# A change to a kernel

A Trainium2 kernel in raw Bass. Each change is traced through the code before it is run; then its result is given, and at the end why.

## The inputs

From the reference program:

~~~python
D_MODEL = 1024
BATCH = 1
SEQ = 512
DEPTH = 2
CHUNK = 64
N_MIXERS = 4
Q_BLOCK = 128
EPS = 1e-6
NEG_INF = -1e30
CONV_WIDTH = 3
MLA_HEADS = 16
MLA_Q_LORA = 256
MLA_KV_LORA = 256
MLA_NOPE = 64
MLA_ROPE = 32
MLA_V = 64
ROPE_THETA = 10000.0
GMLP_BLOCK = 128
GMLP_HALF = 2 * D_MODEL
GMLP_GROUPS = 8
GMLP_GC = GMLP_HALF // GMLP_GROUPS
SWA_WINDOW = 128
WIN_CHUNKS = SWA_WINDOW // CHUNK
WIN_KEYS = WIN_CHUNKS * CHUNK
SWA_Q_HEADS = 16
SWA_KV_HEADS = 4
SWA_GROUP = SWA_Q_HEADS // SWA_KV_HEADS
SWA_HD = 64
REL_BUCKETS = 32
REL_MAX_DIST = 128
FFN_HIDDEN = ((8 * D_MODEL + 3 * 256 - 1) // (3 * 256)) * 256
kernel_name = "hybrid_chunk_causal_interleaved_trunk"
_drawn_inputs = setup_inputs
def setup_inputs(seed: int = 0) -> dict:
    key = jax.random.key(seed)
    ks = iter(jax.random.split(key, 40))
    f32 = jnp.float32
    def w(shape, fan_in):
        return jax.random.normal(next(ks), shape, f32) * fan_in ** -0.5
    def gain(shape):
        return 1.0 + 0.05 * jax.random.normal(next(ks), shape, f32)
    na, nb, ncm, nd = (n_layers_of(m) for m in range(N_MIXERS))
    d = D_MODEL
    return {
        "x": jax.random.normal(next(ks), (BATCH, SEQ, d), f32),
        "norm_mix_g": gain((DEPTH, d)),
        "norm_ffn_g": gain((DEPTH, d)),
        "ffn_w_gate": w((DEPTH, d, FFN_HIDDEN), d),
        "ffn_w_up": w((DEPTH, d, FFN_HIDDEN), d),
        "ffn_w_down": w((DEPTH, FFN_HIDDEN, d), FFN_HIDDEN),
        "final_norm_g": gain((d,)),
        "rel_bias": 0.5 * jax.random.normal(next(ks), (REL_BUCKETS, SWA_Q_HEADS), f32),
        "conv_w_in": w((na, d, 3 * d), d),
        "conv_w": w((na, CONV_WIDTH, d), CONV_WIDTH),
        "conv_w_out": w((na, d, d), d),
        "mla_w_dq": w((nb, d, MLA_Q_LORA), d),
        "mla_q_norm_g": gain((nb, MLA_Q_LORA)),
        "mla_w_uq": w((nb, MLA_Q_LORA, MLA_HEADS * (MLA_NOPE + MLA_ROPE)), MLA_Q_LORA),
        "mla_w_dkv": w((nb, d, MLA_KV_LORA + MLA_ROPE), d),
        "mla_kv_norm_g": gain((nb, MLA_KV_LORA)),
        "mla_w_ukv": w((nb, MLA_KV_LORA, MLA_HEADS * (MLA_NOPE + MLA_V)), MLA_KV_LORA),
        "mla_w_o": w((nb, MLA_HEADS * MLA_V, d), MLA_HEADS * MLA_V),
        "gmlp_w_in": w((ncm, d, 2 * GMLP_HALF), d),
        "gmlp_ln_g": gain((ncm, GMLP_HALF)),
        "gmlp_ln_b": 0.02 * jax.random.normal(next(ks), (ncm, GMLP_HALF), f32),
        "gmlp_w_s": w((ncm, GMLP_GROUPS, GMLP_BLOCK, GMLP_BLOCK), GMLP_BLOCK),
        "gmlp_b_s": gain((ncm, GMLP_GROUPS, GMLP_BLOCK)),
        "gmlp_w_out": w((ncm, GMLP_HALF, d), GMLP_HALF),
        "swa_w_qkv": w((nd, d, (SWA_Q_HEADS + 2 * SWA_KV_HEADS) * SWA_HD), d),
        "swa_sinks": jax.random.normal(next(ks), (nd, SWA_Q_HEADS), f32),
        "swa_w_o": w((nd, SWA_Q_HEADS * SWA_HD, d), SWA_Q_HEADS * SWA_HD),
    }
def setup_inputs(seed=0):
    import zlib
    import numpy as np
    out = dict(_drawn_inputs(seed))
    spreads = {}
    factors = {'mla_q_norm_g': 8.0, 'mla_kv_norm_g': 8.0}
    for name, (base, spread) in spreads.items():
        noise = np.random.default_rng([zlib.crc32(name.encode()), seed]).standard_normal(out[name].shape)
        drawn = base * np.exp(spread * noise) if base else spread * noise
        out[name] = __import__('jax').numpy.asarray(drawn.astype(out[name].dtype))
    for name, factor in factors.items():
        out[name] = (out[name] * factor).astype(out[name].dtype)
    return out
~~~

## The kernel

This version passes the check below. Parts that the changes do not touch are left out, as marked.

~~~python
from contextlib import ExitStack
import concourse.bass as bass
from concourse import mybir
F32 = mybir.dt.float32
F32R = mybir.dt.float32r
ACT = mybir.ActivationFunctionType
ALU = mybir.AluOpType
ds = bass.ds
P = 128
EPS = 1e-6
X_BANK, X_BANKS = 3, 4
STAT_BANK = 7
OPS = 7
X_OF = [0, 1, 2, 3, 5, 4, 6]
def make_plan():
    shape = {
# ... lines 17 to 24 left out
        "last": (6, 1, [0, 1, 2, 3, 0, 1], 4, [2, 3, 0, 1]),
    }
    plan = {"shape": shape, "unit0": {}, "tile0": {}, "home": []}
    slots, prev_unit, nth = [], [], []
    last, count = {}, {}
    banks = []
    for name, (ub, n, unit_slots, tb, tile_banks) in shape.items():
        plan["unit0"][name] = len(slots)
        plan["tile0"][name] = len(banks)
        for i in range(n):
            for u in range(ub):
                s, v = unit_slots[u], len(slots)
                slots.append(s)
                prev_unit.append(last.get(s))
                count[s] = count.get(s, 0) + 1
                nth.append(count[s])
                last[s] = v
# ... lines 42 to 47 left out
    after, trigger = {}, -1
# ... lines 49 to 54 left out
def trunk_kernel(nc, w, consts, out):
    x_dram = w["x"].rearrange("b s d -> (b s) d")
    out_dram = out.rearrange("b s d -> (b s) d")
    S, D = x_dram.shape
    F = w["ffn_w_gate"].shape[2]
    DC = D // P
    FC = F // P
    TB = S // P
    HEADS, NOPE, ROPE, VD = 16, 64, 32, 64
    QK = NOPE + ROPE
    HALF = ROPE // 2
    LORA = w["mla_w_dq"].shape[2]
# ... lines 67 to 71 left out
    assert (S, D, DC, TB, LC) == (512, 1024, 8, 4, 2) and FC % 2 == 0
    plan = make_plan()
    U0, T0, shape = plan["unit0"], plan["tile0"], plan["shape"]
    quarter = [FC // 4 + (q < FC % 4) for q in range(4)]
# ... lines 76 to 83 left out
    L_OFF = [P * j * (j + 1) // 2 for j in range(TB)]
    L_COLS = L_OFF[-1] + TB * P
    PT_OFF = {0: 0, 1: 512, 3: 896, 2: 1024}
    with ExitStack() as ctx:
        cursor = [0]
        ARENA = 207 * 1024
        arena = ctx.enter_context(nc.sbuf_tensor("arena", [P, ARENA // 4], F32))
        base = nc.sbuf_base - ARENA
        def place(name, dims, dt, offset=None):
            size = 4
            for n in dims[1:]:
                size *= n
            size = -(-size // 32) * 32
            if offset is None:
                offset = cursor[0]
                cursor[0] += size
            assert offset + size <= ARENA
            return nc.alloc_sbuf_tensor_at(name, dims, dt, offset=base + offset), offset, offset + size
        xT, _, _ = place("xT", [P, DC, S], F32)
        hid_lo, HL, HL_END = place("hid_lo", [P, FC, S], F32R)
        hid_hi, HID, HID_END = place("hid_hi", [P, FC, S], F32R)
        xg_hi, XG, _ = place("xg_hi", [P, DC, S], F32R)
        xg_lo, _, XG_END = place("xg_lo", [P, DC, S], F32R)
        wgt_hi, WH, _ = place("wgt_hi", [P, 4, 1024], F32R)
        wgt_lo, WL, _ = place("wgt_lo", [P, 4, 1024], F32R)
        raw, RAW, _ = place("raw", [P, 4, 1024], F32)
        inv, INV, _ = place("inv", [P, S], F32)
        sq, SQ, _ = place("sq", [P, S], F32)
        sq_sum, SQ_SUM, _ = place("sq_sum", [P, S], F32)
        ident_t, _, _ = place("ident", [P, P], F32)
        ident = ident_t[:, :]
        mean_r, _, _ = place("mean", [P, P], F32R)
        mean = mean_r[:, :].bitcast(F32)
        sum_hi, _, _ = place("sum_hi", [P, S], F32R, SQ)
        sum_lo, _, _ = place("sum_lo", [P, S], F32R, SQ_SUM)
        gain, _, _ = place("gain", [P, G_ROWS], F32)
        small, _, _ = place("small", [P, 64], F32)
        _, TMP, TMP_END = place("tmp_region", [P, 3848], F32)
        c_r, _, e = place("c_r", [P, S], F32, TMP)
        x_r, _, e = place("x_r", [P, S], F32, e)
        z, _, e = place("z", [P, S + 2], F32, e)
        cv, _, e = place("cv", [P, S], F32, e)
        y, _, e = place("y", [P, S], F32, e)
        N = S // 2
        x_op, _, e = place("x_op", [P, 2, DC // 2, OPS, N], F32R, XG_END - 8 * DC // 2 * OPS * N)
        x_op_hi, x_op_lo = x_op[:, 0], x_op[:, 1]
        assert e == XG_END
        stage, _, _ = place("stage", [P, OPS + 1, N], F32, HL + DC * S * 4)
        hid, _, _ = place("hid", [P, FC, S], F32, HL)
        pair_raw, _, _ = place("pair_raw", [P, 2, DC, 2 * P], F32, RAW)
        op_w_hi, _, _ = place("op_w_hi", [P, 8, S], F32R, WH)
        op_w_lo, _, _ = place("op_w_lo", [P, 8, S], F32R, WL)
        w_sum, _, e = place("w_sum", [P, 4, S], F32, TMP)
        gate_u2, _, e2 = place("gate_u2", [P, 5, N], F32, e)
        gate, u2 = gate_u2[:, 0:4, :], gate_u2[:, 4, :]
        w_u3, _, e2 = place("w_u3", [P, 2, N], F32, e2)
        s1, _, _ = place("s1", [P, N], F32, WH + OPS * S * 4)
        assert e2 <= TMP_END
        res, _, _ = place("res", [P, S], F32, e)
        h, _, _ = place("h", [P, S], F32, TMP + 3 * S * 4)
        rope_s, _, e = place("rope_s", [P, S], F32, TMP + LC * S * 4)
        k_rope, _, e = place("k_rope", [P, S], F32, e)
        inv_lat, _, e = place("inv_lat", [P, S], F32, e)
        w_rope, _, e = place("w_rope", [P, DC, 2 * ROPE], F32, e)
        assert e <= TMP_END
        lat_square, _, _ = place("lat_square", [P, LC, S], F32, TMP)
        lat_sum_lo, _, e = place("lat_sum_lo", [P, S], F32R, TMP)
        lat_sum_hi, _, _ = place("lat_sum_hi", [P, S], F32R, e)
        lat_eps, _, _ = place("lat_eps", [P, S], F32, SQ)
        lat_mean, _, _ = place("lat_mean", [P, S], F32, SQ_SUM)
        x_nat, _, _ = place("x_nat", [P, TB, D], F32, HID)
        gain_rows, _, _ = place("gain_rows", [P, P], F32, HL)
        LAT = DC
        FREE_HI, FREE_LO = HID + (LAT + 2 * LC) * S * 4, HL + (LAT + 2 * LC) * S * 4
        k_T, _, e = place("k_T", [P, HEADS, S], F32, XG)
        assert e <= XG_END
        q_even, _, _ = place("q_even", [P, PAIRS, S], F32, HID)
        q_odd, _, _ = place("q_odd", [P, PAIRS, S], F32, HL)
        q_Ts = [q_even, q_odd]
        v_nat, _, e = place("v_nat", [P, TB, HEADS * VD], F32, FREE_HI)
        mask, _, e = place("mask", [P, S], F32, e)
        q_sin, _, e = place("q_sin", [P, S], F32, e)
        assert e <= HID_END
        prob, _, e = place("prob", [P, 2, L_COLS], F32, FREE_LO)
        c_kv, _, e2 = place("c_kv", [P, LC, S], F32, e)
        c_q, _, e2 = place("c_q", [P, LC, S], F32, e2)
        q_cos, _, e2 = place("q_cos", [P, S], F32, e2)
        assert e2 <= HL_END
        k_own, _, e2 = place("k_own", [P, S], F32, FREE_LO)
        k_other, _, e2 = place("k_other", [P, S], F32, e2)
        assert e2 <= e
        q_turned, _, _ = place("q_turned", [P, 2, 2, S], F32, TMP)
        prob_T, _, e = place("prob_T", [P, 1, L_COLS], F32, e)
        prob_T2, _, e3 = place("prob_T2", [P, 1, L_COLS], F32, TMP + (5 * S + 8) * 4)
        prob_Ts = [prob_T, prob_T2]
# ... lines 179 to 186 stand in the diff
        low, sums, rec = (small[:, 8 * n:8 * n + 8].rearrange("p (b j) -> p b j", b=2) for n in range(3))
        root_c, inv_c = small[:, 32:32 + TB], small[:, 40:40 + TB]
        inv_col, part_c, ss = small[:, 0:TB], small[:, 8:8 + TB], small[:, 16:16 + TB]
        part_sum = small[:, 24:24 + TB]
        ps = ctx.enter_context(nc.psum_tensor("ps", [P, 8, 512], F32))
        def sem(name):
            return ctx.enter_context(nc.semaphore(name))
        ident_in, tables_in, mix_in, gain_in = sem("ident_in"), sem("tables_in"), sem("mix_in"), sem("gain_in")
        x_in = [sem(f"x_in{c}") for c in range(4)]
        raw_in = [sem(f"raw_in{s}") for s in range(4)]
        w_hi, w_lo, w_used = sem("w_hi"), sem("w_lo"), sem("w_used")
        front_hi, front_lo = sem("front_hi"), sem("front_lo")
        mean_set, z_pad, gain_turned, gain_ready = sem("mean_set"), sem("z_pad"), sem("gain_turned"), sem("gain_ready")
        x_turned, x_copied, sq_other, sq_rest = sem("x_turned"), sem("x_copied"), sem("sq_other"), sem("sq_rest")
        tile_free = sem("tile_free")
        x_hi, x_lo = sem("x_hi"), sem("x_lo")
        sq_zero, sq_new, sq_added = sem("sq_zero"), sem("sq_new"), sem("sq_added")
        sum_hi_done, sum_lo_done = sem("sum_hi_done"), sem("sum_lo_done")
        stat_done, root_done, inv_done = sem("stat_done"), sem("root_done"), sem("inv_done")
        conv_step, y_new, y_hi, y_lo = sem("conv_step"), sem("y_new"), sem("y_hi"), sem("y_lo")
        block_done, x_last, ss_done = sem("block_done"), sem("x_last"), sem("ss_done")
        part_summed, inv_spread, inv_picked = sem("part_summed"), sem("inv_spread"), sem("inv_picked")
        gain_row_in, part_done, last_gained = sem("gain_row_in"), sem("part_done"), sem("last_gained")
        h_new, h_hi, h_lo = sem("h_new"), sem("h_hi"), sem("h_lo")
        xg_new, t_new, x_op_split, x_op_done = sem("xg_new"), sem("t_new"), sem("x_op_split"), sem("x_op_done")
# ... lines 212 to 217 stand in the diff
        lat_sq, lat_added, ms_done, lat_scaled = sem("lat_sq"), sem("lat_added"), sem("ms_done"), sem("lat_scaled")
        log_done, lat_eps_done = sem("log_done"), sem("lat_eps_done")
        lat_hi, lat_lo = sem("lat_hi"), sem("lat_lo")
        k_prod, k_out, v_prod, v_out = sem("k_prod"), sem("k_out"), sem("v_prod"), sem("v_out")
        k_rope_in, q_tables_in = sem("k_rope_in"), sem("q_tables_in")
        q_prod, q_nope, q_rot = sem("q_prod"), sem("q_nope"), sem("q_rot")
        q_rope_in = [sem(f"q_rope_in{pair}") for pair in range(PAIRS)]
        s_prod, s_read, exp_done = sem("s_prod"), sem("s_read"), sem("exp_done")
        rec_done, p_ready, p_turned = sem("rec_done"), sem("p_ready"), sem("p_turned")
        pt_front, pt_back, pv_done = sem("pt_front"), sem("pt_back"), sem("pv_done")
        o_hi, o_lo = sem("o_hi"), sem("o_lo")
        inv_ready = sem("inv_ready")
        out_scaled, out_turned, out_nat, stored = (sem(n) for n in ("out_scaled", "out_turned", "out_nat", "stored"))
        out_final = [sem("out_final_ve"), sem("out_final_sc")]
        passed = {e.engine: sem(f"passed_{n}") for n, e in (("sp", nc.sync), ("pool", nc.gpsimd), ("dve", nc.vector))}
        def wait(eng, semaphore, value):
            if isinstance(value, int) and value <= 0:
                return
            eng.wait_ge(semaphore, value)
        def wait_apart(eng, semaphore, value):
# ... lines 238 to 240 left out
        def chunked(m):
            return m.rearrange("(c p) n -> p c n", p=P)
        conv_in, conv_out = chunked(w["conv_w_in"][0]), chunked(w["conv_w_out"][0])
        w_dq, w_uq = chunked(w["mla_w_dq"][0]), chunked(w["mla_w_uq"][0])
        w_dkv, w_ukv, w_o = chunked(w["mla_w_dkv"][0]), chunked(w["mla_w_ukv"][0]), chunked(w["mla_w_o"][0])
        gates = [chunked(w["ffn_w_gate"][l]) for l in range(2)]
        ups = [chunked(w["ffn_w_up"][l]) for l in range(2)]
        downs = [chunked(w["ffn_w_down"][l]) for l in range(2)]
        def down_place(i, u):
            if isinstance(i, int) and i == 0:
                return u // 2, u % 2
            return u % 4, u // 4
        FRONT = 384
        LAST = [(0, 4), (4, 2), (6, 4), (10, 4), (14, 4), (18, 4)]
        def last_home(part, ext, u):
            c0, n = LAST[u]
            if u < 2:
                return ext[:, c0:c0 + n, :].rearrange("p c m -> p (c m)")
            return part[:, u - 2, 0:n * LW]
        def last_chunk(part, ext, c):
# ... lines 261 to 266 stand in the diff
                return downs[1][:, c0:c0 + n, D - LW:D], n, LW
            if name == "conv_in":
                return conv_in[:, :, ds(i * P + (1, 2, 0)[u] * D, P)], DC, P
            if name in ("conv_out", "mla_out"):
                m = conv_out if name == "conv_out" else w_o
                return m[:, :, ds(i * (4 * P) + u * P, P)], DC, P
            if name.startswith("down"):
                q, t = down_place(i, u)
                c0, n = DOWN[q]
                return downs[int(name[-1])][:, c0:c0 + n, ds(i * (2 * P) + t * P, P)], n, P
            if name == "latent":
                m, c0, n = ((w_dkv, 0, P), (w_dkv, P, P), (w_dkv, LORA + ROPE - QK, QK), (w_dq, 0, P), (w_dq, P, P))[u]
                return m[:, :, c0:c0 + n], DC, n
            if name == "kv_up":
                return w_ukv[:, :, u * 512:(u + 1) * 512], LC, 512
            return w_uq[:, :, u * GROUP * QK:(u + 1) * GROUP * QK], LC, GROUP * QK
        def unit_numbers(name, i, u):
            ub, n, slots, _, _ = shape[name]
            if isinstance(i, int):
                v = U0[name] + ub * i + u
# ... lines 287 to 311 left out
        def unit_hi(eng, name, i, u):
# ... lines 313 to 315 left out
            if name == "last":
                if u >= 2:
                    eng.wait_ge(w_used, U0["down1"] + 2 * 8 + 4 + (u - 2) + 1)
                nc.scalar.activation(last_home(wgt_hi, ext_hi, u), raw[:, s, 0:n * LW], ACT.Copy).then_inc(w_hi, 1)
# ... lines 320 to 328 left out
            for dst, src in split_parts(name, s, n, width, wgt_hi):
                ins = nc.scalar.activation(dst, src, ACT.Copy)
            ins.then_inc(w_hi, 1)
        def unit_lo(eng, name, i, u):
# ... lines 333 to 335 left out
            if name == "last":
                nc.vector.tensor_tensor(last_home(wgt_lo, ext_lo, u), raw[:, s, 0:n * LW],
                                        last_home(wgt_hi, ext_hi, u).bitcast(F32), ALU.subtract).then_inc(w_lo, 1)
                return
            if width == QK:
                nc.vector.tensor_tensor(w_rope[:, :, :], w_rope[:, :, :], gain[:, rows["mix1"]:rows["mix1"] + DC].unsqueeze(2)
                                        .broadcast_to([P, DC, 2 * ROPE]), ALU.mult).then_inc(w_lo, 1)
                return
            for (dst, src), (hi, _) in zip(split_parts(name, s, n, width, wgt_lo),
                                           split_parts(name, s, n, width, wgt_hi)):
                ins = nc.vector.tensor_tensor(dst, src, hi.bitcast(F32), ALU.subtract)
            ins.then_inc(w_lo, 1)
        def prepare(eng, make, name, i, u):
            ub, n, slots, _, _ = shape[name]
# ... lines 350 to 355 left out
        def product(acc, wh, wl, xh, xl, first, last, onto=False):
            nc.tensor.matmul(acc, wh, xh, start=first, stop=False, skip_group_check=onto)
            nc.tensor.matmul(acc, wh, xl, start=False, stop=False, skip_group_check=onto)
            return nc.tensor.matmul(acc, wl, xh, start=False, stop=last, skip_group_check=onto)
        def tile_wait(eng, name, i, t):
            _, _, _, tb, banks = shape[name]
# ... lines 362 to 367 left out
        def chunk_products(name, i, u, ks, ready, ready0, bank=None):
# ... lines 369 to 376 left out
            hi, lo = (xg_hi, xg_lo) if ready is x_lo else (hid_hi, hid_lo)
            acc = ps[:, shape[name][4][u] if bank is None else bank, :]
            for k in ks:
# ... lines 380 to 384 left out
                ins = product(acc, wgt_hi[:, s, col], wgt_lo[:, s, col], hi[:, k, :], lo[:, k, :],
# ... lines 386 to 430 left out
        def v_count(n):
            return n + 1 - (n + 1) // TB
        PAIRS_F = FC // 2
# ... lines 434 to 475 left out
        def _(sp):
# ... lines 477 to 502 left out
            for name in shape:
                ub, n = shape[name][0:2]
# ... lines 505 to 529 left out
            for t in range(TB):
# ... lines 531 to 533 left out
            sp.wait_ge(stored, 16 * TB)
# ... lines 535 to 542 left out
        def _(pool):
# ... lines 544 to 546 left out
            def load_gains(row, g):
                n = g.shape[0]
# ... lines 549 to 558 left out
            def add_square(n, m, ready, count):
                wait(pool, ready, count)
                wait(pool, sq_added, m + squares_before(n))
                nc.gpsimd.tensor_tensor(sq[:, :], xT[:, ds(m, 1), :].rearrange("p a s -> p (a s)"),
                                        xT[:, ds(m, 1), :].rearrange("p a s -> p (a s)"), ALU.mult).then_inc(sq_new, 1)
                wait(pool, sq_new, m + (squares_before(n) + 1 - n // 2))
                pool.wait_ge(sq_zero, n // 2 + 1)
                nc.gpsimd.tensor_tensor(sq_sum[:, :], sq_sum[:, :], sq[:, :], ALU.add).then_inc(sq_added, 1)
            def weight_sums(l, i, par):
# ... lines 568 to 574 left out
                nc.gpsimd.tensor_tensor(wide(w_sum, 0), b["A21"], b["A22"], ALU.add).then_inc(sum_done, 1)
# ... lines 576 to 587 left out
            def normalise(hd):
                par = hd % 2
                for n, js in enumerate(((3, 1), (2, 0))):
                    pool.wait_ge(rec_done, 2 * hd + n + 1)
                    for j in js:
                        blk = prob[:, par, L_OFF[j]:L_OFF[j] + (j + 1) * P]
                        ins = nc.gpsimd.tensor_scalar(blk, blk, rec[:, par, j:j + 1], 1.0, ALU.mult, ALU.mult)
                ins.then_inc(p_ready, 1)
            def o_weights_lo(u):
# ... lines 597 to 600 left out
                nc.gpsimd.tensor_tensor(wgt_lo[:, s, :], raw[:, s, :], wgt_hi[:, s, :].bitcast(F32),
                                        ALU.subtract).then_inc(w_lo, 1)
            for n, name in ((1, "conv_out"), (2, "down0"), (3, "mla_out"), (4, "down1")):
# ... lines 604 to 611 left out
                else:
                    if n == 4:
                        pool.wait_ge(op_used, op_no(1, PAIRS_F - 1, 1, OPS))
                        pool.dma_start(gain_row[:, :], w["final_norm_g"][D - LW:D].unsqueeze(0).broadcast_to([P, LW])
# ... lines 616 to 622 left out
        def _(sc):
# ... lines 624 to 641 left out
            def front_unit_hi(u):
                sc.wait_ge(raw_in[u], 16)
                nc.scalar.activation(wgt_hi[:, u, 0:512], raw[:, u, 0:512], ACT.Copy).then_inc(front_hi, 1)
                nc.scalar.activation(wgt_hi[:, u, 512:1024], raw[:, u, 512:1024], ACT.Copy).then_inc(w_hi, 1)
# ... lines 646 to 670 left out
            def conv_body(i, first=False):
# ... lines 672 to 675 left out
                nc.scalar.activation(chunk(hid_hi, i), y[:, :], ACT.Copy).then_inc(y_hi, 1)
# ... lines 677 to 682 left out
            def x_op_hi_of(l, c, step, first, last):
                sc.wait_ge(t_new, DC * 2 * l + 4 * c + (1, 3, 4)[step])
                nc.scalar.activation(x_op_hi[:, c, first:last, :], stage[:, first + 1:last + 1, :],
# ... lines 686 to 713 left out
            def ffn(l, n_root):
                def hidden_hi(q):
                    nc.scalar.activation(hid_hi[:, 2 * q:2 * q + 2, :], hid[:, 2 * q:2 * q + 2, :], ACT.Copy).then_inc(h_hi, 2)
# ... lines 717 to 797 left out
            def latent_hi(k, g):
                for c in range(LC):
# ... lines 800 to 802 left out
                    nc.scalar.activation(hid_hi[:, LAT + n, :], src, ACT.Copy,
# ... lines 804 to 863 left out
            def head_out(pair):
                sc.wait_ge(pv_done, pair + 1)
                nc.scalar.activation(hid_hi[:, pair, :], ps[:, 6 + pair % 2, :], ACT.Copy).then_inc(o_hi, 1)
# ... lines 867 to 890 left out
            def down1_body(i, first=False):
                for u in range(8):
                    if i == 2 and u == 7:
                        prepare(sc, unit_hi, "down1", i, u)
                        prepare(sc, unit_hi, "last", 0, 0)
# ... lines 896 to 907 left out
            prepare(sc, unit_hi, "last", 0, 1)
            for t in range(TB):
                sc.wait_ge(x_last, t + 1)
                nc.scalar.activation(h[:, 0:LW], o_nat[:, t, D - LW:D], ACT.Square,
# ... lines 912 to 921 left out
        def _(ve):
# ... lines 923 to 927 left out
            def gain_lo(m, count, g):
                wait(ve, x_hi, count + 1)
                nc.vector.scalar_tensor_tensor(chunk(xg_lo, m), chunk(xT, m), gain[:, ds(m + rows[g], 1)],
                                               chunk(xg_hi, m).bitcast(F32), ALU.mult, ALU.subtract).then_inc(x_lo, 1)
            for m in range(DC):
                ve.wait_ge(x_hi, m + 1)
                nc.vector.scalar_tensor_tensor(xg_lo[:, m, :], ps[:, X_BANK + m % X_BANKS, :],
                                               gain[:, rows["mix0"] + m:rows["mix0"] + m + 1],
                                               xg_hi[:, m, :].bitcast(F32), ALU.mult, ALU.subtract).then_inc(x_lo, 1)
                if m in (0, 3):
                    u = m // 3
                    ve.wait_ge(front_hi, u + 1)
                    nc.vector.tensor_tensor(wgt_lo[:, u, 0:512], raw[:, u, 0:512], wgt_hi[:, u, 0:512].bitcast(F32),
                                            ALU.subtract).then_inc(front_lo, 1)
                    ve.wait_ge(w_hi, u + 1)
                    nc.vector.tensor_tensor(wgt_lo[:, u, 512:1024], raw[:, u, 512:1024],
                                            wgt_hi[:, u, 512:1024].bitcast(F32), ALU.subtract).then_inc(w_lo, 1)
                elif m == 6:
                    unit_lo(ve, *plan["home"][2])
            for n, part in enumerate((x_r, y)):
# ... lines 948 to 950 left out
                nc.vector.tensor_tensor(c_r[:, :], c_r[:, :], part[:, :], ALU.add).then_inc(sq_rest, 1)
# ... lines 952 to 955 left out
            nc.vector.tensor_tensor(c_r[:, :], c_r[:, :], sq_sum[:, :], ALU.add).then_inc(sq_rest, 1)
# ... lines 957 to 964 left out
            def conv_body(i, first=False, bank=0):
# ... lines 966 to 968 left out
                nc.vector.tensor_tensor(c_r[:, :], ps[:, bank, :], inv[:, :], ALU.mult).then_inc(tile_free, 1)
                prepare(ve, unit_lo, "conv_in", i, int(first))
                wait(ve, w_used, unit + 2)
                nc.vector.tensor_tensor(x_r[:, :], ps[:, bank + 1, :], inv[:, :], ALU.mult).then_inc(tile_free, 1)
                wait(ve, tile_free, i * 3 + (T0["conv_in"] + 2))
                nc.vector.tensor_tensor(z[:, 2:S + 2], c_r[:, :], x_r[:, :], ALU.mult).then_inc(conv_step, 1)
                wait(ve, conv_step, step + 1)
                nc.vector.tensor_scalar(cv[:, :], z[:, 2:S + 2], gain[:, ds(i + rows["tap2"], 1)], None,
                                        ALU.mult).then_inc(conv_step, 1)
                wait(ve, conv_step, step + 2)
                nc.vector.scalar_tensor_tensor(x_r[:, :], z[:, 1:S + 1], gain[:, ds(i + rows["tap1"], 1)], cv[:, :],
                                               ALU.mult, ALU.add).then_inc(conv_step, 1)
                wait(ve, conv_step, step + 3)
                nc.vector.scalar_tensor_tensor(cv[:, :], z[:, 0:S], gain[:, ds(i + rows["tap0"], 1)], x_r[:, :],
                                               ALU.mult, ALU.add).then_inc(conv_step, 1)
                prepare(ve, unit_lo, "conv_in", i, 1 + int(first))
                wait(ve, w_used, unit + 3)
                nc.vector.tensor_tensor(c_r[:, :], ps[:, bank + 2, :], inv[:, :], ALU.mult).then_inc(tile_free, 1)
                wait(ve, tile_free, i * 3 + (T0["conv_in"] + 3))
                wait(ve, conv_step, step + 4)
                nc.vector.tensor_tensor(y[:, :], c_r[:, :], cv[:, :], ALU.mult).then_inc(y_new, 1)
                wait(ve, y_hi, i + 1)
                nc.vector.tensor_tensor(chunk(hid_lo, i), y[:, :], chunk(hid_hi, i).bitcast(F32),
# ... lines 992 to 999 left out
            def first_sums(l):
# ... lines 1001 to 1005 left out
                nc.vector.tensor_tensor(wide(w_sum, 0), b["A21"], b["A22"], ALU.add).then_inc(sum_done, 1)
# ... lines 1007 to 1018 left out
            def residual(m, bank, used):
                wait(ve, w_used, used)
                nc.vector.tensor_tensor(chunk(xT, m), ps[:, bank, :], chunk(xT, m), ALU.add).then_inc(tile_free, 1)
            def scaled_residual(l, m, bank, used):
                wait(ve, w_used, used)
                nc.vector.tensor_tensor(res[:, :], ps[:, bank, :], inv[:, :], ALU.mult).then_inc(res_new, 1)
                wait(ve, res_new, m + (DC * l + 1))
                nc.vector.tensor_tensor(chunk(xT, m), res[:, :], chunk(xT, m), ALU.add).then_inc(tile_free, 1)
            def x_op_lo_of(l, c, step, first, last):
                ve.wait_ge(x_op_split, 12 * l + 3 * c + step + 1)
                nc.vector.tensor_tensor(x_op_lo[:, c, first:last, :], stage[:, first + 1:last + 1, :],
                                        x_op_hi[:, c, first:last, :].bitcast(F32), ALU.subtract).then_inc(x_op_done, 1)
            def out_body(name, i):
                l = int(name == "mla_out")
                for u in range(4):
# ... lines 1034 to 1041 left out
                    def add_square():
                        if m:
# ... lines 1044 to 1046 left out
                            nc.vector.tensor_tensor(sq_sum[:, :], sq_sum[:, :], sq[:, :], ALU.add).then_inc(sq_added, 1)
# ... lines 1048 to 1074 left out
            def ffn(l, n_inv):
                def hidden_lo(q):
                    ve.wait_ge(h_hi, FC * l + 2 * q + 2)
                    nc.vector.tensor_tensor(hid_lo[:, 2 * q:2 * q + 2, :], hid[:, 2 * q:2 * q + 2, :],
                                            hid_hi[:, 2 * q:2 * q + 2, :].bitcast(F32), ALU.subtract).then_inc(h_lo, 2)
                quarters = hid[:, :, :].rearrange("p c (h n) -> p (c h) n", h=2)
                def group(i, par, first=False, last=False):
                    g, op0 = group_no(l, i, par), op_no(l, i, par, 0)
                    nxt = None if last and par else after(l, i, par)
                    then = None if last else after(*nxt)
# ... lines 1085 to 1105 left out
                    if early:
                        nc.vector.tensor_tensor(to[:, 3, 0:P], ps[:, b0 + 1, 0:P], s1[:, 0:P], ALU.add).then_inc(c11_done, 1)
                        nc.vector.tensor_tensor(to[:, 3, P:N], ps[:, b0 + 1, P:N], s1[:, P:N], ALU.add).then_inc(s1_read, 1)
                        nc.vector.tensor_tensor(u2, ps[:, b0 + 1, N:S], s1[:, :], ALU.add).then_inc(u2_done, 1)
                        weights(1)
                    else:
                        nc.vector.tensor_tensor(to[:, 3, :], ps[:, b0 + 1, 0:N], s1[:, :], ALU.add).then_inc(s1_read, 1)
                        weights(1)
                        wait(ve, s1_read, g + 1)
                        nc.vector.tensor_tensor(to[:, 3, :], ps[:, b0 + 1, N:S], to[:, 3, :], ALU.add).then_inc(c11_done, 1)
                    wait(ve, u2_done, g + 1)
                    nc.vector.tensor_tensor(w_u3[:, :, :], ps[:, b0 + 2, :].rearrange("p (h n) -> p h n", h=2),
                                            u2.unsqueeze(1).broadcast_to([P, 2, N]), ALU.add).then_inc(w_u3_done, 1)
# ... lines 1119 to 1128 left out
                    nc.vector.tensor_tensor(to[:, 2, :], ps[:, b0 + 3, N:S], w_u3[:, 0, :], ALU.add).then_inc(c12_done, 1)
                    nc.vector.tensor_tensor(to[:, 0:2, :], ps[:, b0 + 2:b0 + 4, 0:N],
                                            w_u3[:, 1, :].unsqueeze(1).broadcast_to([P, 2, N]),
                                            ALU.add).then_inc(set_read, 1)
# ... lines 1133 to 1139 left out
                    if par:
                        wait(ve, act_done, i + (PAIRS_F * l + 1))
                        nc.vector.tensor_tensor(pair, pair, gate, ALU.mult).then_inc(h_new, 1)
                    else:
                        wide_gate = gate.rearrange("p (a h) n -> p a (h n)", a=2)
                        nc.vector.tensor_tensor(wide_gate, wide_gate, inv[:, :].unsqueeze(1).broadcast_to([P, 2, S]),
                                                ALU.mult).then_inc(gate_new, 1)
# ... lines 1147 to 1151 left out
                for par in range(2):
                    group(PAIRS_F - 1, par, last=True)
# ... lines 1154 to 1174 left out
            def v_copy(n):
                if n % TB == TB - 1:
                    ve.wait_ge(w_used, U0["kv_up"] + 2 * (n // TB) + 2)
                else:
                    ve.wait_ge(v_prod, v_count(n))
                nc.vector.tensor_copy(v_nat[:, n % TB, (n // TB) * 512:(n // TB + 1) * 512],
                                      ps[:, 4 + n % 3, :]).then_inc(v_out, 1)
            def add_squares(k):
                ve.wait_ge(lat_sq, LC * (k + 1))
                nc.vector.tensor_tensor(lat_square[:, 0, :], lat_square[:, 0, :], lat_square[:, 1, :],
                                        ALU.add).then_inc(lat_added, 1)
            def latent_mean(k):
                ve.wait_ge(stat_done, 4 + k)
                nc.vector.scalar_tensor_tensor(lat_mean[:, :], ps[:, STAT_BANK, :], float(D // LORA), lat_eps[:, :], ALU.mult,
                                               ALU.add).then_inc(ms_done, 1)
# ... lines 1190 to 1192 left out
            def latent_lo(k, g):
                c_ = (c_kv, c_q)[k]
                for c in range(LC):
                    n = LC * k + c
                    ve.wait_ge(lat_hi, n + 1)
                    nc.vector.scalar_tensor_tensor(hid_lo[:, LAT + n, :], c_[:, c, :],
                                                   gain[:, rows[g] + c:rows[g] + c + 1],
                                                   hid_hi[:, LAT + n, :].bitcast(F32), ALU.mult,
# ... lines 1201 to 1204 left out
            nc.vector.tensor_scalar(lat_eps[:, :], ps[:, STAT_BANK, :], EPS, EPS, ALU.add, ALU.mult).then_inc(lat_eps_done, 1)
# ... lines 1206 to 1210 left out
            for c in range(LC):
                nc.vector.tensor_tensor(c_kv[:, c, :], ps[:, c, :], inv_lat[:, :], ALU.mult).then_inc(lat_scaled, 1)
# ... lines 1213 to 1217 left out
            for tok, p0 in halves:
                ins = nc.vector.tensor_tensor(k_rope[NOPE:P, tok], ps[p0:p0 + 2 * ROPE, LC, tok],
                                              k_own[p0:p0 + 2 * ROPE, tok], ALU.mult)
            ins.then_inc(rope_step, 1)
            for tok, p0 in halves:
                ins = nc.vector.tensor_tensor(rope_s[NOPE:QK, tok], ps[p0 + ROPE:p0 + 2 * ROPE, LC, tok],
                                              k_other[p0 + ROPE:p0 + 2 * ROPE, tok], ALU.mult)
            ins.then_inc(rope_step, 1)
            for tok, p0 in halves:
                ins = nc.vector.tensor_tensor(rope_s[QK:P, tok], ps[p0:p0 + ROPE, LC, tok], k_other[p0:p0 + ROPE, tok], ALU.mult)
# ... lines 1228 to 1232 left out
            nc.vector.tensor_tensor(k_rope[NOPE:P, :], k_rope[NOPE:P, :], rope_s[NOPE:P, :], ALU.add).then_inc(rope_step, 1)
            add_squares(1)
            ve.wait_ge(rope_step, 3)
            nc.vector.tensor_tensor(k_rope[NOPE:P, :], k_rope[NOPE:P, :], inv[NOPE:P, :], ALU.mult).then_inc(k_rope_done, 1)
# ... lines 1237 to 1245 left out
            for c in range(LC):
                nc.vector.tensor_tensor(c_q[:, c, :], c_q[:, c, :], inv_lat[:, :], ALU.mult).then_inc(lat_scaled, 1)
            latent_lo(1, "q_norm")
            for n in range(1, TB):
                v_copy(n)
            for u in range(2):
                prepare(ve, unit_lo, "kv_up", 0, u)
                for n in range(TB + 2 * u, TB + 2 * u + 2):
                    v_copy(n)
            def rotate(g):
# ... lines 1256 to 1264 left out
                nc.vector.tensor_tensor(q_turned[:, g % 2, 0, :], acc, q_cos[:, :], ALU.mult)
                nc.vector.tensor_tensor(q_turned[:, g % 2, 1, :], acc, q_sin[:, :], ALU.mult).then_inc(q_rot, 1)
            def row_low(hd, ns=(0, 1, 2, 3)):
# ... lines 1268 to 1270 left out
                for n in ns:
# ... lines 1272 to 1276 left out
                    ins = nc.vector.tensor_tensor_reduce(
                        prob[:, par, L_OFF[j]:L_OFF[j] + W], ps[:, bank, col:col + W], mask[:, S - W:S],
                        -SCALE, 3.0e38, ALU.add, ALU.min, low[:, par, j:j + 1])
# ... lines 1280 to 1297 left out
            def head_out(pair):
                ve.wait_ge(o_hi, pair + 1)
                nc.vector.tensor_tensor(hid_lo[:, pair, :], ps[:, 6 + pair % 2, :], hid_hi[:, pair, :].bitcast(F32),
# ... lines 1301 to 1330 left out
            def copy_out(m, bank):
                wait(ve, out_turned, m + 1)
                nc.vector.tensor_copy(o_nat[:, :, ds(m * P, P)],
                                      ps[:, bank, :].rearrange("p (t f) -> p t f", t=TB)).then_inc(out_nat, 1)
            def down1_body(i, first=False):
                for u in range(8):
# ... lines 1337 to 1340 left out
                    if i == 2 and u == 7:
                        prepare(ve, unit_lo, "down1", i, u)
                        prepare(ve, unit_lo, "last", 0, 0)
# ... lines 1344 to 1349 left out
                    copy_out(0, 4)
            down1_body(0, first=True)
            down1_body(1)
            down1_body(2)
            prepare(ve, unit_lo, "last", 0, 1)
            spread = res[:, :].rearrange("p (t f) -> p t f", t=TB)
            nc.vector.tensor_tensor(spread, inv[:, :].rearrange("p (t f) -> p t f", t=TB),
                                    ident.unsqueeze(1).broadcast_to([P, TB, P]), ALU.mult).then_inc(inv_spread, 1)
            ve.wait_ge(inv_spread, 1)
            nc.vector.reduce_sum(inv_col, spread, axis=mybir.AxisListType.X).then_inc(inv_picked, 1)
            copy_out(DC - 3, 5)
            copy_out(DC - 2, 4)
            copy_out(DC - 1, 5)
            ve.wait_ge(stat_done, 7)
            nc.vector.reduce_sum(part_sum, ps[:, STAT_BANK, :].rearrange("p (t f) -> p t f", t=TB),
                                 axis=mybir.AxisListType.X).then_inc(part_summed, 1)
            ve.wait_ge(part_summed, 1)
            nc.vector.tensor_scalar(part_c, part_sum, 1.0 / D, EPS, ALU.mult, ALU.add).then_inc(part_done, 1)
            for t in range(TB):
                tail = o_nat[:, t, D - LW:D]
# ... lines 1370 to 1375 stand in the diff
                ve.wait_ge(gain_row_in, 16)
                nc.vector.tensor_tensor(res[:, 0:LW], tail, gain_row[:, :], ALU.mult).then_inc(last_gained, 1)
                ve.wait_ge(root_done, t + 1)
                nc.vector.reciprocal(inv_c[:, t:t + 1], root_c[:, t:t + 1]).then_inc(inv_done, 1)
                ve.wait_ge(inv_done, t + 1)
                ve.wait_ge(last_gained, t + 1)
                nc.vector.tensor_scalar(o_nat[:, t, FRONT:D - LW], o_nat[:, t, FRONT:D - LW], inv_c[:, t:t + 1], None, ALU.mult)
                nc.vector.tensor_scalar(tail, res[:, 0:LW], inv_c[:, t:t + 1], None, ALU.mult).then_inc(out_final[0], 1)
        @block.tensor
        def _(pe):
            def turn_x(m):
                if m % 2 == 0:
                    pe.wait_ge(x_in[m // 2], 16)
                if m >= X_BANKS:
                    pe.wait_ge(x_copied, m - X_BANKS + 1)
                for t in range(TB):
                    ins = nc.tensor.transpose(ps[:, X_BANK + m % X_BANKS, t * P:(t + 1) * P],
                                              x_nat[:, t, m * P:(m + 1) * P], ident)
                ins.then_inc(x_turned, 1)
# ... lines 1395 to 1408 left out
            def wide_phase(name, ready, ready0, norm=None):
                first_two(name, ready, ready0, norm)
                for u in range(2, shape[name][0]):
                    chunk_products(name, 0, u, every, ready, ready0)
                later_bodies(name, ready, ready0)
            def later_bodies(name, ready, ready0, first=1):
                with pe.Fori(first, shape[name][1]) as i:
                    for u in range(shape[name][0]):
# ... lines 1417 to 1422 left out
            def down_unit(name, i, u):
# ... lines 1424 to 1430 left out
                for k in range(n):
                    c = c0 + k
                    if isinstance(i, int) and i == 0 and t == 0:
                        pe.wait_ge(h_lo, l * FC + c + 1)
                    col = slice(k * P, k * P + P)
                    ins = product(ps[:, t, :], wgt_hi[:, s, col], wgt_lo[:, s, col], hid_hi[:, c, :],
                                  hid_lo[:, c, :], c == 0, c == FC - 1)
                ins.then_inc(w_used, 1)
            def front(u, k):
                return ps[:, shape["conv_in"][4][u], :], slice(k * P, k * P + P)
            def hi_of_x(u, k):
                acc, col = front(u, k)
                nc.tensor.matmul(acc, wgt_hi[:, u, col], xg_hi[:, k, :], start=k == 0, stop=False)
            def lo_of_weights(u, k):
                acc, col = front(u, k)
                nc.tensor.matmul(acc, wgt_lo[:, u, col], xg_hi[:, k, :], start=False, stop=False)
            def lo_of_x(u, k):
                acc, col = front(u, k)
                nc.tensor.matmul(acc, wgt_hi[:, u, col], xg_lo[:, k, :], start=False, stop=False)
# ... lines 1450 to 1495 left out
            def seven_product(l, i, par, p, ks, first=False):
# ... lines 1497 to 1506 left out
                if p == 4 and not first:
                    both = ps[:, 4 * par + bank, :].rearrange("p (h n) -> p h n", h=2)
                    for k in ks:
                        nc.tensor.matmul(both, op_w_hi[:, p, k * P:(k + 1) * P], x_op[:, :, k, x, :],
# ... lines 1511 to 1564 left out
            def rope_tile():
                tile_wait(pe, "latent", 0, LC)
                pe.wait_ge(w_lo, U0["latent"] + LC + 1)
                for k in range(DC):
                    for n in range(2):
                        p0, tok = (NOPE, 0)[n], slice(n * N, (n + 1) * N)
                        ins = nc.tensor.matmul(ps[p0:p0 + 2 * ROPE, LC, tok], w_rope[:, k, :], xT[:, k, tok],
# ... lines 1572 to 1581 left out
            def q_tile(g, t):
                s = shape["q_up"][2][g]
# ... lines 1584 to 1593 left out
                for c in range(LC):
                    at = 3 * c + (2, 0, 1)[t]
                    col = slice(at * P, (at + 1) * P)
                    ins = product(ps[:, q_bank(g, t), :], wgt_hi[:, s, col], wgt_lo[:, s, col], lat(hid_hi, LC + c),
                                  lat(hid_lo, LC + c), c == 0, c == LC - 1)
# ... lines 1599 to 1613 left out
            for half in range(2):
                units = [U0["kv_up"] + 2 * half + n for n in range(2)]
                slot = plan["slots"][units[0]]
                for pair in range(4):
# ... lines 1618 to 1628 left out
                    for c in range(LC):
# ... lines 1630 to 1632 left out
                        wh, wl = (part[:, s, col:col + P] for part in (wgt_hi, wgt_lo))
                        ins = product(ps[:, n_k % 4, :], wh, wl, lat(hid_hi, c), lat(hid_lo, c), c == 0, c == LC - 1)
# ... lines 1635 to 1638 left out
                for b in range(TB):
# ... lines 1640 to 1644 left out
                    tok = slice(b * P, (b + 1) * P)
                    for c in range(LC):
                        vh, vl = (part[:, slot:slot + 2, 512 + c * 256:768 + c * 256] for part in (wgt_hi, wgt_lo))
                        acc = ps[:, 4 + n_v % 3, :].rearrange("p (s n) -> p s n", s=2)
                        nc.tensor.matmul(acc, lat(hid_hi, c)[:, tok], vh, start=c == 0, stop=False)
                        nc.tensor.matmul(acc, lat(hid_hi, c)[:, tok], vl, start=False, stop=False)
                        ins = nc.tensor.matmul(acc, lat(hid_lo, c)[:, tok], vh, start=False, stop=c == LC - 1)
                    if b == TB - 1:
# ... lines 1653 to 1656 left out
            def turn(hd):
# ... lines 1658 to 1661 left out
                for bs in ((0,), (2,), (1, 3)):
                    for b in bs:
                        bank, col = {0: (3, 0), 2: (5, 0), 1: (4, 0), 3: (4, 384)}[b]
                        for j in range(b, TB):
# ... lines 1666 to 1668 left out
            def weigh(pair):
# ... lines 1670 to 1675 left out
                for b in range(TB):
                    n = (TB - b) * P
                    for par in range(2):
                        hd = 2 * pair + par
                        ins = nc.tensor.matmul(ps[VD * par:VD * par + VD, 6 + pair % 2, b * P:S],
                                               v_nat[:, b, hd * VD:(hd + 1) * VD],
                                               prob_Ts[par][:, 0, PT_OFF[b]:PT_OFF[b] + n], start=b == 0,
                                               stop=b == TB - 1)
# ... lines 1684 to 1686 left out
            pe.wait_ge(v_out, 2 * TB - 2)
# ... lines 1688 to 1692 left out
            pe.wait_ge(v_out, 2 * TB)
# ... lines 1694 to 1726 left out
            def turn_out(m, buf):
                wait(pe, out_scaled, m + 1)
                wait(pe, out_nat, m)
                for t in range(TB):
                    ins = nc.tensor.transpose(ps[:, 4 + buf, t * P:(t + 1) * P], o_chunk[:, buf, t * P:(t + 1) * P], ident)
                ins.then_inc(out_turned, 1)
            for u in range(8):
                down_unit("down1", 0, u)
            turn_out(0, 0)
            for i in range(1, 3):
                down_tile("down1", i, 0, turn=lambda: turn_out(2 * i - 1, 1))
                down_tile("down1", i, 1, turn=lambda: turn_out(2 * i, 0))
            def turn_rest():
                pe.wait_ge(out_nat, DC - 2)
                for buf in range(2):
                    for t in range(TB):
                        ins = nc.tensor.transpose(ps[:, 4 + buf, t * P:(t + 1) * P],
                                                  xT[:, DC - 2 + buf, t * P:(t + 1) * P], ident)
                    ins.then_inc(out_turned, 1)
                pe.wait_ge(inv_ready, 6)
                pe.wait_ge(sq_added, squares_before(5) - 2)
                for t in range(TB):
                    ins = nc.tensor.transpose(ps[:, STAT_BANK, t * P:(t + 1) * P], sq_sum[:, t * P:(t + 1) * P], ident)
                ins.then_inc(stat_done, 1)
# ... lines 1751 to 1765 stand in the diff
        "mla_w_ukv", "mla_w_o"]
def shape_constants(seq, rope_dim, theta=10000.0):
    import numpy as np
    ident = np.eye(P, dtype=np.float32)
    mask = np.zeros((P, seq), np.float32)
    mask[0:P // 2, seq - P // 2:seq] = -1e30
    inv = (np.float32(theta) ** (-np.arange(0, rope_dim, 2, dtype=np.float32) / np.float32(rope_dim))).astype(np.float32)
    ang = inv[:, None] * np.arange(seq, dtype=np.float32)[None, :]
    cos, sin = np.cos(ang), np.sin(ang)
    q_cos = np.concatenate([cos] * 8)
    q_sin = np.concatenate([sin] * 8)
    k_own, k_other = np.zeros((P, seq), np.float32), np.zeros((P, seq), np.float32)
    k_own[:] = np.concatenate([cos, cos, cos, -cos] * 2)
    k_other[:] = np.concatenate([sin, sin, -sin, sin] * 2)
    return np.concatenate([ident, mask, q_cos, q_sin, k_own, k_other], axis=1).astype(np.float32)
def kernel(**inputs):
    import numpy as np
    import concourse.bacc as bacc
    from concourse.bass_utils import run_bass_kernel_spmd as run
    nc = bacc.Bacc("TRN2", target_bir_lowering=False, num_devices=1)
    arrays, args = {}, {}
    for name in _INS:
        a = np.ascontiguousarray(inputs[name])
        arrays[f"in_{name}"] = a
        args[name] = nc.dram_tensor(f"in_{name}", a.shape, mybir.dt.from_np(a.dtype), kind="ExternalInput").ap()
    shape = inputs["x"].shape
    table = shape_constants(shape[1], 32)
    arrays["constants"] = table
    consts = nc.dram_tensor("constants", table.shape, F32, kind="ExternalInput").ap()
    out = nc.dram_tensor("out", shape, F32, kind="ExternalOutput").ap()
# ... lines 1796 to 1798 left out
~~~

## The check

Each version is built for the chip and then run in the instruction-level simulator with its race detector on. The run must end, and the outputs must be finite and agree with the reference within bounds. A version can fail by a data race, a semaphore race, a deadlock, NaN or inf, wrong values, a read of memory that it has not written, or a refusal by the build. The simulator fills memory that was never written with NaN and refuses most reads of bytes that still belong to an earlier tile.

## Change 1, to the kernel above

~~~diff
--- before.py
+++ after.py
@@ -179,8 +179,10 @@
         assert e <= HL_END and e3 <= TMP_END
         o_nat, _, e = place("o_nat", [P, TB, D], F32, XG)
         LW = 2 * P
-        ext_hi, _, e = place("ext_hi", [P, 6, LW], F32R, e)
-        ext_lo, _, e = place("ext_lo", [P, 6, LW], F32R, e)
+        ext, _, e = place("ext", [P, 2, 6, LW], F32R, e)
+        ext_hi, ext_lo = ext[:, 0], ext[:, 1]
+        wgt, _, wgt_end = place("wgt", [P, 2, 4, 1024], F32R, WH)
+        assert wgt_end == RAW and 2 * WL == WH + RAW
         gain_row, _, e = place("gain_row", [P, LW], F32, e)
         assert e <= XG_END
         o_chunk, _, e = place("o_chunk", [P, 2, S], F32, TMP)
@@ -212,6 +214,7 @@
         pair_in = [sem("pair_in_gate"), sem("pair_in_up")]
         sum_done, sum_ve, op_hi, op_lo, op_used = sem("sum_done"), sem("sum_ve"), sem("op_hi"), sem("op_lo"), sem("op_used")
         s1_done, s1_read, w_u3_done, c12_done = sem("s1_done"), sem("s1_read"), sem("w_u3_done"), sem("c12_done")
+        tail_half = sem("tail_half")
         c11_done, u2_done = sem("c11_done"), sem("u2_done")
         set_read, gate_new, act_done, res_new = sem("set_read"), sem("gate_new"), sem("act_done"), sem("res_new")
         rope_step, k_rope_done = sem("rope_step"), sem("k_rope_done")
@@ -261,6 +264,10 @@
             if c < 6:
                 return ext[:, c, :]
             return part[:, (c - 6) // 4, (c - 6) % 4 * LW:((c - 6) % 4 + 1) * LW]
+        def last_both(c):
+            if c < 6:
+                return ext[:, :, c, :]
+            return wgt[:, :, (c - 6) // 4, (c - 6) % 4 * LW:((c - 6) % 4 + 1) * LW]
         def source(name, i, u):
             if name == "last":
                 c0, n = LAST[u]
@@ -1370,6 +1377,10 @@
                 ve.wait_ge(out_nat, DC)
                 ve.wait_ge(inv_picked, 1)
                 ve.wait_ge(block_done, t + 1)
+                if t < TB - 1:
+                    nc.vector.scalar_tensor_tensor(tail, ps[:, shape["last"][4][t], LW:2 * LW], inv_col[:, t:t + 1], tail,
+                                                   ALU.mult, ALU.add).then_inc(tail_half, 1)
+                    ve.wait_ge(tail_half, t + 1)
                 nc.vector.scalar_tensor_tensor(tail, ps[:, shape["last"][4][t], 0:LW], inv_col[:, t:t + 1], tail,
                                                ALU.mult, ALU.add).then_inc(x_last, 1)
                 ve.wait_ge(x_last, t + 1)
@@ -1751,15 +1762,21 @@
             for t in range(TB):
                 tok = slice(t * P, (t + 1) * P)
                 tile_wait(pe, "last", 0, t)
-                for c in range(FC):
+                both = ps[:, shape["last"][4][t], :].rearrange("p (h m) -> p h m", h=2)
+                for c in range(FC) if t < TB - 1 else ():
                     if t == 0 and c in [c0 for c0, _ in LAST]:
                         pe.wait_ge(w_lo, U0["last"] + [c0 for c0, _ in LAST].index(c) + 1)
+                    nc.tensor.matmul(both, hid_hi[:, c, tok], last_both(c), start=c == 0, stop=False)
+                    if t == 0 and c == 3 * FC // 4:
+                        turn_out(DC - 3, 1)
+                    if t == 1 and c == 3 * FC // 4:
+                        turn_rest()
+                for c in range(FC) if t < TB - 1 else ():
+                    ins = nc.tensor.matmul(both[:, 0, :], hid_lo[:, c, tok], last_chunk(wgt_hi, ext_hi, c), start=False,
+                                           stop=c == FC - 1)
+                for c in range(FC) if t == TB - 1 else ():
                     ins = product(ps[:, shape["last"][4][t], 0:LW], hid_hi[:, c, tok], hid_lo[:, c, tok],
                                   last_chunk(wgt_hi, ext_hi, c), last_chunk(wgt_lo, ext_lo, c), c == 0, c == FC - 1)
-                    if t == 0 and c == FC // 2:
-                        turn_out(DC - 3, 1)
-                    if t == 1 and c == FC // 2:
-                        turn_rest()
                 ins.then_inc(block_done, 1)
 _INS = ["x", "norm_mix_g", "norm_ffn_g", "ffn_w_gate", "ffn_w_up", "ffn_w_down", "final_norm_g", "conv_w_in",
         "conv_w", "conv_w_out", "mla_w_dq", "mla_q_norm_g", "mla_w_uq", "mla_w_dkv", "mla_kv_norm_g",
~~~

### Trace

1. Hunks in order.
 - (a) `ext` [P,2,6,256] F32R replaces the separate `ext_hi` and `ext_lo`. A new `wgt` [P,2,4,1024] F32R lies at WH, with an assert.
 - (b) New semaphore `tail_half`.
 - (c) New helper `last_both(c)`, which reads `ext` or `wgt`.
 - (d) VectorE tail loop: for t=0..2 an extra add of the second half of banks 2, 3, 0, then an increment of and a wait on `tail_half`.
 - (e) TensorE last phase: for t=0..2 one 512-wide product, then a 256-wide pass with `hid_lo`. Tile t=3 keeps `product`. `turn_out` and `turn_rest` move from c==FC//2 to c==3*FC//4.

2. Sizes. FFN_HIDDEN is (8959//768)*256 = 2816, so FC=22, FC//2=11 and 3*FC//4=16. LW=256. LAST covers 4+2+4+4+4+4 = 22 chunks.

3. Placement of `ext`. The old pair took 2*6*256*4 = 12288 bytes per partition; the new tensor takes 2*6*256*4 = 12288. The value of `e` passed on to `gain_row` is unchanged. `ext[:, 0]` starts at the old `ext_hi` and `ext[:, 1]` starts 6144 bytes later, at the old `ext_lo`. `last_home` slices `ext[:, c0:c0+n, :]` from its own parameter, and (c m) is still contiguous with step 256. The same way of splitting is used by `x_op_hi, x_op_lo = x_op[:, 0], x_op[:, 1]`.

4. Placement of `wgt`. `wgt_hi`, `wgt_lo` and `raw` are placed in succession. Each of the first two takes 4*1024*4 = 16384 bytes, so WL = WH+16384 and RAW = WH+32768. `wgt_end` is WH+32768 = RAW. 2*WL = 2*WH+32768 = WH+RAW. Both asserts hold, and index 1 of `wgt` is exactly `wgt_lo`.

5. Who writes what `last_both` reads? For c<6, `last_home(wgt_hi, ext_hi, u)` with u=0,1 writes `ext[:, 0, c]`, and `unit_lo` writes `ext[:, 1, c]`. For c=6, slot 0, columns 0:256: unit 2 writes `part[:, 0, 0:1024]`. For c=21: (15//4, 15%4) = (3,3), columns 768:1024, written by unit 5 through `part[:, 3, ...]`. These writes go under the names `wgt_hi` and `wgt_lo`, while the read is under `wgt`. The bytes are the same and the dtype is F32R on both sides. Written memory is a matter of bytes, and both halves are filled before the read if the waits hold. Whether a builder check goes by tensor name is not something the printed lines or the Trainium skill settle; that leaves a small doubt, not a finding.

6. Do the waits cover both halves? At t=0 the wait occurs at c=0,4,6,10,14,18 for `w_lo` of U0["last"]+1..+6, each before that chunk's matmul. `unit_lo` subtracts the hi part, so it follows the ScalarE copy, and its completion implies hi and lo together. Tiles 1 to 3 and the `hid_lo` pass come later on TensorE, after all six waits. No earlier read of the lo half was introduced.

7. Operand legality. Moving operand: [128 partitions, 2, 256], outer step 1536 elements in `ext` or 4096 in `wgt`, inner step 1; 512 columns. Output `both` is [128,2,256] over one bank, 2048 bytes. The Trainium skill's page "PSUM — Partial Sum Buffer" limits a matmul to one bank of 512 fp32, and this is exactly one. Stationary `hid_hi[:, c, tok]` is 128 by 128. The partition dimension is dim 0 in each operand, and the later steps stay within the row of the tensor.

8. Accumulation bits. t=0, bank 2: c=0 with start=True clears and overwrites all 512 columns; half 0 holds hi·w_hi and half 1 holds hi·w_lo. c=1..21 add to both. The second pass, c=0..21, has start=False on `both[:, 0, :]` only, so its bits are set and it adds lo·w_hi. Half 0 = hi·w_hi + lo·w_hi, half 1 = hi·w_lo: the three terms of `product`. Nothing starts again in bank 2. Banks 3 and 0 for t=1,2 behave alike. For t=3, bank 1, `product` starts at c=0 on 0:256 and half 1 is never read.

9. Does a group check object to a stop on half the region? The stop comes only at `both[:, 0, :]`, c=21, while half 1 never sees one. In `weigh`, a group starts over 0:S at b=0, continues over narrower `b*P:S`, and stops over 384:512, with no `skip_group_check` in the printed call. `head_out` then reads the whole bank. So narrowing continuation and stop, and a later read outside the stopped columns, are accepted. The hardware gives the stop flag no effect of its own.

10. Interleaved transposes. At t=0, c=16, `turn_out(5, 1)` writes bank 5; the open group is in bank 2. At t=1, c=16, `turn_rest` writes banks 4, 5 and 7; the open group is in bank 3. A `first_mm` clear touches its own bank only, so the partial sums survive. In both tiles the call is inside the first loop, is reached once, and leaves the outer `ins` untouched, as each helper has its own.

11. Could moving the turns from 11 to 16 close a cycle? Before c=16 TensorE now also waits for unit 4 (c=14); the wait for unit 5 is at 18. Does VectorE need `out_turned` 6 to produce unit 4? The VectorE order is `down1_body(2)`, which includes `prepare(..., "last", 0, 0)`, then `prepare(..., "last", 0, 1)`, the spread and reduce, and then `copy_out(DC - 3, 5)`, which waits for `out_turned` 6. No printed `unit_lo` follows that copy. The slot waits in `unit_hi` for u=2..5 are U0["down1"]+21..+24, all in down1, finished before this phase. ScalarE has its `prepare` calls before its `x_last` waits. The body of `prepare` is left out, but the wait for unit 5 at c=18 was always later than the turn, and all prepares precede the copy. No cycle.

12. Then `turn_rest` waits for `out_nat` 6, given by `copy_out(5)` after `turn_out(5)` in t=0; by t=1 TensorE has passed that. VectorE's copies 6 and 7 and its `stat_done` 7 wait are satisfied by `turn_rest`, and only then does it wait for `block_done` 1. TensorE does not depend on any last-phase `x_last`, since banks 2,3,0,1 are distinct.

13. `block_done`. For t<3 `ins` is the final `hid_lo` matmul; matmuls complete in program order by the page "TensorE: Matmul & The Clock Gate", so the full bank is complete. For t=3 the first two loops run over `()` and `ins` comes from `product`. Four increments, values 1..4.

14. VectorE additions. The input `ps[..., LW:2*LW]` is the only PSUM tensor, `tail` is in SBUF, and `inv_col` is a scalar. The output equals the second input elementwise. The next instruction reads and writes `tail`. The engine page warns that the drain does not make a same-engine read safe; `ve.wait_ge(tail_half, t + 1)` supplies values 1,2,3 for t=0,1,2 from a single incrementer. At t=3 the half-1 add is skipped along with its wait. `inv_col` is covered by `inv_picked`.

15. Bank collisions: while VectorE reads bank 2, TensorE is at bank 3 or later; the copies of banks 4 and 5 and the reduction of bank 7 follow `out_turned` or `stat_done`. ScalarE reads `tail` only after `x_last`, which the second add increments.

16. Weighing: no fault stands. The riskiest new access is the VectorE chain on `tail`, closed by `ve.wait_ge(tail_half, t + 1)`; next is the split group of step 8, closed by start=c==0 over the full `both`. Remaining doubt concerns builder handling of the `wgt` alias. The forecast is that the version should pass.

Verdict before the run: it passes the check (chance of passing: 88 in 100).

### Result

The version read memory that it had not written, or went out of bounds.

~~~text
RuntimeError: Attempt to read data for sbuf tensor wgt_112 (id: 70) accessed memory that's potentially conflicting with
  - wgt_hi_54 (line 101, 
~~~

## Trying a fix

The read goes through `wgt_112` (id 70), the tensor that `last_both` slices for c>=6. The conflict is with `wgt_hi_54`; its line 101 is the return in `place`, shared by every placed tensor. The message is cut after that. For "last" units 2 to 5, `last_home` writes through `wgt_hi` and `wgt_lo`, and nothing writes through `wgt`. So at c=6 the matmul reads bytes held by another tensor. Step 5 had the arithmetic and left this as a doubt: matching bytes and dtype do not suffice. The change's separate `place("wgt", ...)` set it off. Writes and reads need one tensor. Making `wgt_hi` and `wgt_lo` views of `wgt` at their first placement mends all of them, as already done for `ext` and `x_op`, and keeps the wide product.

~~~diff
--- before.py
+++ after.py
@@ -105,6 +105,7 @@
         xg_hi, XG, _ = place("xg_hi", [P, DC, S], F32R)
         xg_lo, _, XG_END = place("xg_lo", [P, DC, S], F32R)
-        wgt_hi, WH, _ = place("wgt_hi", [P, 4, 1024], F32R)
-        wgt_lo, WL, _ = place("wgt_lo", [P, 4, 1024], F32R)
+        wgt, WH, _ = place("wgt", [P, 2, 4, 1024], F32R)
+        wgt_hi, wgt_lo = wgt[:, 0], wgt[:, 1]
+        WL = WH + 4 * 1024 * 4
         raw, RAW, _ = place("raw", [P, 4, 1024], F32)
         inv, INV, _ = place("inv", [P, S], F32)
@@ -182,6 +183,5 @@
         ext, _, e = place("ext", [P, 2, 6, LW], F32R, e)
         ext_hi, ext_lo = ext[:, 0], ext[:, 1]
-        wgt, _, wgt_end = place("wgt", [P, 2, 4, 1024], F32R, WH)
-        assert wgt_end == RAW and 2 * WL == WH + RAW
+        assert 2 * WL == WH + RAW
         gain_row, _, e = place("gain_row", [P, LW], F32, e)
         assert e <= XG_END
~~~

Every write and read of the weight slots now belongs to one tensor. Its 32768 bytes equal the old pair, so WH, WL, RAW and the arena total stay put and the assert holds. The new risk is a left-out line, likely in `split_parts`, that needs a tensor where a view now stands; printed uses only slice, as with `x_op_hi`. The wide read or the split PSUM group could still hide a second fault, but passing is likely. Chance of passing: 88 in 100.

The patched version passed the check.

The run confirms that one tensor for writer and reader lifts the refusal; the patched version was not run on a chip. The program is as before: same addresses, same instructions, only the check is quiet. It gives up no part of the change. The forecast's "Every write and read of the weight slots now belongs to one tensor" is false: `op_w_hi`, `op_w_lo` and `s1` still lie at WH and WL under their own names.

## Why change 1 failed

The rule that decides the case is in the stated check: most reads of bytes that still belong to an earlier tile are refused, this matmul's among them, and writing under one name does not hand the bytes to a second name. Before the change, `last_chunk` read chunks 6 to 21 through `wgt_hi` and `wgt_lo`, the names that `last_home` writes them through. On a chip the same bytes likely hold finished hi and lo weights, ordered by the `w_lo` waits.

The trace in hindsight. Step 5 noted that "These writes go under the names `wgt_hi` and `wgt_lo`, while the read is under `wgt`", then held that "Written memory is a matter of bytes" and left the name as "a small doubt, not a finding". That was assumed against the check's own text on bytes that still belong to an earlier tile. Hunk (a) showed the contrast: it makes `ext_hi` and `ext_lo` slices of `ext`, but places `wgt` afresh at WH. Step 4 proved the addresses equal, which does not answer whose bytes they are. Step 16 then ranked the `tail` chain as the riskiest access. Steps 8, 9 and 14, on the split group and the `tail` chain, hold: the patched version keeps those lines and passed.

To carry over. When a change places a second tensor over bytes in use in order to read them in a new shape, check that the bytes are written under that same tensor before the read; equal addresses and dtypes do not satisfy this simulator, while slices of one tensor do.
